# A change to a kernel

A Trainium2 kernel in Tile for eight cores. Each change is traced through the code before it is run; then its result is given, and at the end why.

## The reference

~~~python
import math
import jax, jax.numpy as jnp
from jax import lax
import numpy as np
D_MODEL = 1024
BATCH = 1
SEQ = 1024
DEPTH = 1
PLE_DIM = 256
N_DIFF_HEADS = 8
DIFF_HEAD_DIM = 64
DIFF_V_DIM = 2 * DIFF_HEAD_DIM
N_RET_HEADS = 4
RET_KEY_DIM = 128
RET_VAL_DIM = 2 * RET_KEY_DIM
D_FF = 4 * D_MODEL
Q_BLOCK = 128
RET_CHUNK = 128
EPS = 1e-6
DIFF_QK_W = N_DIFF_HEADS * 2 * DIFF_HEAD_DIM
DIFF_V_W = N_DIFF_HEADS * DIFF_V_DIM
RET_QK_W = N_RET_HEADS * RET_KEY_DIM
RET_V_W = N_RET_HEADS * RET_VAL_DIM
IN_SPLITS = (DIFF_QK_W, DIFF_QK_W, DIFF_V_W,
             RET_QK_W, RET_QK_W, RET_V_W, RET_V_W,
             D_MODEL, D_MODEL)
D_IN = sum(IN_SPLITS)
kernel_name = "hybrid_diffattn_retention_gated_block"
def rms_norm(x, g):
    xf = x.astype(jnp.float32)
    y = xf * lax.rsqrt(jnp.mean(xf * xf, axis=-1, keepdims=True) + EPS)
    return (y * g.astype(jnp.float32)).astype(x.dtype)
def alibi_slopes(n_heads):
    return 2.0 ** (-8.0 * jnp.arange(1, n_heads + 1, dtype=jnp.float32) / n_heads)
def diff_attention(q, k, v, lam):
    B, S, H, _, d = q.shape
    e = v.shape[-1]
    n_blocks = S // Q_BLOCK
    scale = d ** -0.5
    kpos = jnp.arange(S)
    slopes = alibi_slopes(H)[:, None, None, None]
    def block(i):
        start = i * Q_BLOCK
        qb = lax.dynamic_slice_in_dim(q, start, Q_BLOCK, axis=1)
        s = jnp.einsum('bqhcd,bkhcd->bhcqk', qb, k).astype(jnp.float32) * scale
        qpos = start + jnp.arange(Q_BLOCK)
        dist = (qpos[:, None] - kpos[None, :]).astype(jnp.float32)
        logits = jnp.where(dist >= 0, s - slopes * dist, -jnp.inf)
        probs = jax.nn.softmax(logits, axis=-1)
        a = probs[:, :, 0] - lam * probs[:, :, 1]
        return jnp.einsum('bhqk,bkhe->bqhe', a.astype(v.dtype), v)
    out = lax.map(block, jnp.arange(n_blocks))
    return out.transpose(1, 0, 2, 3, 4).reshape(B, S, H, e)
def retention(q, k, v):
    B, S, H, dk = q.shape
    dv = v.shape[-1]
    C = RET_CHUNK
    n_chunks = S // C
    dt = q.dtype
    log_gamma = jnp.log(1.0 - 2.0 ** (-5.0 - jnp.arange(H, dtype=jnp.float32)))
    pos = jnp.arange(C, dtype=jnp.float32)
    rel = pos[:, None] - pos[None, :]
    decay_intra = jnp.where(rel >= 0, jnp.exp(log_gamma[:, None, None] * rel), 0.0).astype(dt)
    q_decay = jnp.exp(log_gamma[None, :] * (pos[:, None] + 1.0)).astype(dt)
    k_decay = jnp.exp(log_gamma[:, None] * (C - 1.0 - pos[None, :])).astype(dt)
    chunk_decay = jnp.exp(log_gamma * C).astype(dt)
    k = k * (dk ** -0.5)
    to_chunks = lambda t: t.reshape(B, n_chunks, C, H, t.shape[-1]).transpose(1, 0, 2, 3, 4)
    qc, kc, vc = to_chunks(q), to_chunks(k), to_chunks(v)
    def step(R, inp):
        qi, ki, vi = inp
        s = jnp.einsum('bnhk,bmhk->bhnm', qi, ki) * decay_intra
        intra = jnp.einsum('bhnm,bmhv->bnhv', s, vi)
        cross = jnp.einsum('bnhk,bhkv->bnhv', qi, R) * q_decay[None, :, :, None]
        R_new = R * chunk_decay[None, :, None, None] + jnp.einsum('bmhk,bmhv,hm->bhkv', ki, vi, k_decay)
        return R_new, intra + cross
    R0 = jnp.zeros((B, H, dk, dv), dt)
    _, out = lax.scan(step, R0, (qc, kc, vc))
    return out.transpose(1, 0, 2, 3, 4).reshape(B, S, H, dv)
def setup_float32(seed: int = 0) -> dict:
    key = jax.random.key(0)
    ks = jax.random.split(key, 24)
    f32 = jnp.float32
    nrm = lambda k, shape, s: (jax.random.normal(k, shape, f32) * s)
    gain = lambda k, shape: 1.0 + 0.02 * jax.random.normal(k, shape, f32)
    L = DEPTH
    return {
        "x": nrm(ks[0], (BATCH, SEQ, D_MODEL), 1.0),
        "p": nrm(ks[1], (DEPTH, BATCH, SEQ, PLE_DIM), 1.0),
        "g_mix": gain(ks[2], (L, D_MODEL)),
        "w_in": nrm(ks[3], (L, D_MODEL, D_IN), D_MODEL ** -0.5),
        "lam_q1": nrm(ks[4], (L, DIFF_HEAD_DIM), 0.1),
        "lam_k1": nrm(ks[5], (L, DIFF_HEAD_DIM), 0.1),
        "lam_q2": nrm(ks[6], (L, DIFF_HEAD_DIM), 0.1),
        "lam_k2": nrm(ks[7], (L, DIFF_HEAD_DIM), 0.1),
        "g_diff_sub": gain(ks[8], (L, DIFF_V_DIM)),
        "g_ret_sub": gain(ks[9], (L, N_RET_HEADS, RET_VAL_DIM)),
        "w_branch_diff": nrm(ks[10], (L, DIFF_V_W, D_MODEL), DIFF_V_W ** -0.5),
        "w_branch_ret": nrm(ks[11], (L, RET_V_W, D_MODEL), RET_V_W ** -0.5),
        "w_out": nrm(ks[12], (L, D_MODEL, D_MODEL), D_MODEL ** -0.5),
        "g_mlp": gain(ks[13], (L, D_MODEL)),
        "w_ff1": nrm(ks[14], (L, D_MODEL, D_FF), D_MODEL ** -0.5),
        "w_ff2": nrm(ks[15], (L, D_FF, D_MODEL), D_FF ** -0.5),
        "g_ple": gain(ks[16], (L, D_MODEL)),
        "w_ple_gate": nrm(ks[17], (L, D_MODEL, D_MODEL), D_MODEL ** -0.5),
        "w_ple": nrm(ks[18], (L, PLE_DIM, D_MODEL), PLE_DIM ** -0.5),
        "g_final": gain(ks[19], (D_MODEL,)),
    }
def reference_float32(x, p, g_mix, w_in, lam_q1, lam_k1, lam_q2, lam_k2, g_diff_sub, g_ret_sub,
              w_branch_diff, w_branch_ret, w_out, g_mlp, w_ff1, w_ff2, g_ple, w_ple_gate,
              w_ple, g_final):
    B, S, _ = x.shape
    split_idx = list(np.cumsum(IN_SPLITS)[:-1])
    for i in range(DEPTH):
        h = rms_norm(x, g_mix[i])
        proj = h @ w_in[i]
        qa, ka, va, qr, kr, vr, gr, gate_a, gate_r = jnp.split(proj, split_idx, axis=-1)
        lam_init = 0.8 - 0.6 * math.exp(-0.3 * i)
        lam = (jnp.exp(jnp.sum(lam_q1[i] * lam_k1[i]).astype(jnp.float32))
               - jnp.exp(jnp.sum(lam_q2[i] * lam_k2[i]).astype(jnp.float32)) + lam_init)
        qa = qa.reshape(B, S, N_DIFF_HEADS, 2, DIFF_HEAD_DIM)
        ka = ka.reshape(B, S, N_DIFF_HEADS, 2, DIFF_HEAD_DIM)
        va = va.reshape(B, S, N_DIFF_HEADS, DIFF_V_DIM)
        ya = diff_attention(qa, ka, va, lam)
        ya = (rms_norm(ya, g_diff_sub[i]) * (1.0 - lam_init)).reshape(B, S, DIFF_V_W)
        qr = qr.reshape(B, S, N_RET_HEADS, RET_KEY_DIM)
        kr = kr.reshape(B, S, N_RET_HEADS, RET_KEY_DIM)
        vr = vr.reshape(B, S, N_RET_HEADS, RET_VAL_DIM)
        yr = rms_norm(retention(qr, kr, vr), g_ret_sub[i]).reshape(B, S, RET_V_W)
        yr = jax.nn.silu(gr) * yr
        mixed = (jax.nn.sigmoid(gate_a) * (ya @ w_branch_diff[i])
                 + jax.nn.sigmoid(gate_r) * (yr @ w_branch_ret[i]))
        x = x + mixed @ w_out[i]
        h2 = rms_norm(x, g_mlp[i])
        x = x + jnp.square(jax.nn.relu(h2 @ w_ff1[i])) @ w_ff2[i]
        gate_p = jax.nn.sigmoid(rms_norm(x, g_ple[i]) @ w_ple_gate[i])
        x = x + gate_p * (p[i] @ w_ple[i])
    return rms_norm(x, g_final)
_drawn_inputs = setup_float32
def setup_float32(seed=0):
    import zlib
    import numpy as np
    out = dict(_drawn_inputs(seed))
    spreads = {}
    factors = {'g_mix': 2.93,
     'lam_k1': 4.391,
     'lam_q2': 4.605,
     'g_diff_sub': 178.721,
     'g_ret_sub': 75.953,
     'g_mlp': 10.022,
     'g_ple': 200.0,
     'g_final': 22.994,
     'p': 8.0,
     'w_ple_gate': 8.0,
     'w_ple': 8.0}
    for name, (base, spread) in spreads.items():
        noise = np.random.default_rng([zlib.crc32(name.encode()), seed]).standard_normal(out[name].shape)
        drawn = base * np.exp(spread * noise) if base else spread * noise
        out[name] = __import__('jax').numpy.asarray(drawn.astype(out[name].dtype))
    for name, factor in factors.items():
        out[name] = (out[name] * factor).astype(out[name].dtype)
    return out
def setup_inputs():
    return {k: jnp.asarray(v).astype(jnp.bfloat16) for k, v in setup_float32(0).items()}
def reference(**inputs):
    out = reference_float32(**{k: v.astype(jnp.float32) for k, v in inputs.items()})
    return jax.tree.map(lambda v: v.astype(jnp.bfloat16), out)
~~~

## The kernel

This version passes the check below.

~~~python
import numpy as np
from contextlib import ExitStack
import concourse.bass as bass
import concourse.tile as tile
from concourse import mybir
F32 = mybir.dt.float32
F16 = mybir.dt.float16
BF16 = mybir.dt.bfloat16
ACT = mybir.ActivationFunctionType
ALU = mybir.AluOpType
GROUPS = [list(range(8))]
EPS = 1e-6
P = 128
NT = 8
def input_shard_spec():
    return {}
def _tables():
    f = np.float64
    ident = np.eye(P, dtype=np.float16)
    q = np.arange(P)[:, None].astype(f)
    u = np.arange(1024)[None, :].astype(f)
    bias = np.zeros((8, P, 1024), np.float16)
    for h in range(8):
        slope = 2.0 ** (-(h + 1))
        dist = q + 896 - u
        bias[h] = np.where(dist >= 0, -slope * dist, -60000.0).astype(np.float16)
    m = np.arange(P).astype(f)
    dm = np.zeros((8, P, P), np.float16)
    cst = np.zeros((8, P, 2), np.float32)
    qd = np.zeros((8, P, P), np.float32)
    for c in range(8):
        g = np.log(1.0 - 2.0 ** (-5.0 - (c // 2)))
        dm[c] = np.where(m[None, :] >= m[:, None], np.exp(-g * (m[:, None] + 1)), 0.0)
        cst[c, :, 0] = np.exp(g * (P - 1 - m))
        cst[c, :, 1] = np.exp(g * P)
        qd[c] = np.exp(g * (m + 1))[None, :]
    return ident, bias, dm, cst, qd
def kernel(tc, ins, outs):
    nc = tc.nc
    out = outs[0]
    ident_np, bias_np, dm_np, cst_np, qd_np = _tables()
    ident_d = nc.inline_tensor(ident_np, name="ident_tab")
    bias_d = nc.inline_tensor(bias_np, name="bias_tab")
    dm_d = nc.inline_tensor(dm_np, name="dm_tab")
    cst_d = nc.inline_tensor(cst_np, name="cst_tab")
    qd_d = nc.inline_tensor(qd_np, name="qd_tab")
    pid = nc.sync.partition_id()
    w_in = ins["w_in"]
    with ExitStack() as st:
        const = st.enter_context(tc.sbuf_pool(name="const", bufs=1))
        ring = st.enter_context(tc.sbuf_pool(name="ring", bufs=13))
        small = st.enter_context(tc.sbuf_pool(name="small", bufs=4))
        attn_stack = ExitStack()
        attn = attn_stack.enter_context(tc.sbuf_pool(name="attn", bufs=1))
        ps_stack = ExitStack()
        sps = ps_stack.enter_context(tc.psum_pool(name="sps", bufs=2))
        mm = ps_stack.enter_context(tc.psum_pool(name="mm", bufs=2))
        at = ps_stack.enter_context(tc.psum_pool(name="at", bufs=1))
        def slot(shape, dt=BF16):
            return ring.tile(shape, dt, name="w", tag="w")
        def load_cols(src):
            r = []
            for j in range(src.shape[1] // 512):
                t = slot([P, NT, 512])
                nc.sync.dma_start(out=t[:], in_=src[:, j * 512:(j + 1) * 512].rearrange("(k p) c -> p k c", p=P))
                r.append(t)
            return r
        def w_sec(dst, off):
            nc.sync.dma_start(
                out=dst, in_=w_in[0, :, bass.ds(off, P)].rearrange("(k p) c -> p k c", p=P)
            )
        head = pid // 2
        ident = const.tile([P, P], F16, name="ident")
        xs = [slot([P, 4, 1024]) for _ in range(2)]
        def load_x(t):
            nc.sync.dma_start(out=xs[t // 4][:, t % 4, :], in_=ins["x"][0, t * P:(t + 1) * P, :])
        load_x(0)
        load_x(1)
        grow = const.tile([40, P], BF16, name="grow")
        nc.sync.dma_start(out=ident[:], in_=ident_d[:, :])
        for j, n in enumerate(("g_mix", "g_mlp", "g_ple", "g_final", "g_ret_sub")):
            src = ins[n][:] if n == "g_final" else ins[n].rearrange("l h v -> (l h v)") if n == "g_ret_sub" else ins[n][0, :]
            nc.sync.dma_start(out=grow[j * 8:(j + 1) * 8, :], in_=src.rearrange("(k p) -> k p", p=P))
        load_x(2)
        load_x(3)
        wq = slot([P, NT, 384])
        w_sec(wq[:, :, 0:128], pid * 128)
        w_sec(wq[:, :, 128:256], pid * 128 + 1024)
        for t in range(4, 8):
            load_x(t)
        w_sec(wq[:, :, 256:384], pid * 128 + 2048)
        biasT = attn.tile([P, 1024], F16, name="biasT")
        nc.sync.dma_start(out=biasT[:], in_=bias_d[bass.ds(pid, 1), :, :].rearrange("o p f -> p (o f)"))
        lamt = const.tile([P, 4, 64], BF16, name="lamt")
        for j, n in enumerate(("lam_q1", "lam_k1", "lam_q2", "lam_k2")):
            nc.sync.dma_start(out=lamt[:, j, :], in_=ins[n][0, :].partition_broadcast(P))
        wr = slot([P, NT, 256])
        w_sec(wr[:, :, 0:128], head * 128 + 3072)
        w_sec(wr[:, :, 128:256], head * 128 + 3584)
        wv = slot([P, NT, 256])
        w_sec(wv[:, :, 0:128], pid * 128 + 4096)
        w_sec(wv[:, :, 128:256], pid * 128 + 5120)
        dmT = attn.tile([P, P], F16, name="dmT")
        nc.sync.dma_start(out=dmT[:], in_=dm_d[bass.ds(pid, 1), :, :].rearrange("o p f -> p (o f)"))
        qd = attn.tile([P, P], F32, name="qd")
        nc.sync.dma_start(out=qd[:], in_=qd_d[bass.ds(pid, 1), :, :].rearrange("o p f -> p (o f)"))
        cst = const.tile([P, 2], F32, name="cst")
        nc.sync.dma_start(out=cst[:], in_=cst_d[bass.ds(pid, 1), :, :].rearrange("o p f -> p (o f)"))
        kdec, cdec = cst[:, 0:1], cst[:, 1:2]
        gcol = const.tile([P, 1], BF16, name="gcol")
        nc.sync.dma_start(out=gcol[:], in_=ins["g_diff_sub"][0, :].rearrange("(p o) -> p o", o=1))
        hT = [ring.tile([P, NT, 512], F16, name="hT", tag="hT", bufs=2) for _ in range(2)]
        misc = slot([P, 4, 1024])
        xown, pown = misc[:, 2, :], misc[:, 3, 0:256]
        nc.sync.dma_start(out=xown, in_=ins["x"][0, bass.ds(pid * 128, 128), :])
        nc.sync.dma_start(out=pown, in_=ins["p"][0, 0, bass.ds(pid * 128, 128), :])
        wga = load_cols(w_in[0, :, 6144:7168])
        wgr = load_cols(w_in[0, :, 7168:8192])
        wpl = misc[:, 0:2, :]
        nc.sync.dma_start(out=wpl, in_=ins["w_ple"][0, :, :].rearrange("(k p) c -> p k c", p=P))
        wbr = load_cols(ins["w_branch_ret"][0, :, :])
        wbd = load_cols(ins["w_branch_diff"][0, :, :])
        wo = load_cols(ins["w_out"][0, :, :])
        wf1 = load_cols(ins["w_ff1"][0, :, :])
        wf2 = {}
        for b, fh in ((0, 0), (1, 0), (0, 1), (1, 1), (2, 0), (2, 1), (3, 0), (3, 1)):
            t = wf2[b, fh] = slot([P, 16, 256])
            nc.sync.dma_start(out=t[:], in_=ins["w_ff2"][0, fh * 2048:(fh + 1) * 2048, b * 256:(b + 1) * 256]
                              .rearrange("(k p) c -> p k c", p=P))
        wpg = load_cols(ins["w_ple_gate"][0, :, :])
        nc.scalar.preload_act_table_set("natural_log_exp_and_others")
        eps = const.tile([P, 3], F32, name="eps")
        for j, v in enumerate((EPS, EPS / 256, EPS / 65536)):
            nc.vector.memset(eps[:, j:j + 1], v)
        mhalf = const.tile([P, 1], F32, name="mhalf")
        nc.vector.memset(mhalf[:], -0.5)
        ones = const.tile([P, P], BF16, name="ones")
        nc.vector.memset(ones[:], 1.0)
        identb = const.tile([P, P], BF16, name="identb")
        nc.vector.tensor_copy(identb[:], ident[:])
        gc32 = const.tile([P, 1], F32, name="gc32")
        lprod = const.tile([P, 2, 64], F32, name="lprod")
        lsum = const.tile([P, 2], F32, name="lsum")
        lexp = const.tile([P, 2], F32, name="lexp")
        neglam = const.tile([P, 1], F32, name="neglam")
        gT = const.tile([P, 5, NT], F32, name="gT")
        pg = at.tile([P, 40], BF16, name="pg", tag="pa")
        nc.tensor.transpose(pg[:], grow[:], identb[0:40, 0:40])
        nc.vector.tensor_copy(gT[:], pg[:].rearrange("p (j k) -> p j k", k=NT))
        G_MLP, G_PLE, G_RET = 1.0 / 16, 1.0 / 256, 64.0
        nc.vector.tensor_scalar(gT[:, 1, :], gT[:, 1, :], G_MLP, None, ALU.mult)
        nc.vector.tensor_scalar(gT[:, 2, :], gT[:, 2, :], G_PLE, None, ALU.mult)
        nc.vector.tensor_scalar(gT[:, 3, :], gT[:, 3, :], G_PLE, None, ALU.mult)
        nc.vector.tensor_scalar(gT[:, 4, :], gT[:, 4, :], G_RET, None, ALU.mult)
        def rstd_to(r, ss, n, scale=1.0):
            s2 = scale * scale
            nc.vector.tensor_scalar(r, ss, s2 / n, EPS * s2, ALU.mult, ALU.add)
            nc.gpsimd.tensor_tensor(r, r, mhalf[:, 0:r.shape[1]], ALU.pow)
        def rstd_wide(r, ss, n, j=0):
            nc.scalar.activation(r, ss, ACT.Ln, scale=(1.0, G_MLP ** 2, G_PLE ** 2)[j] / n, bias=eps[:, j:j + 1])
            nc.scalar.activation(r, r, ACT.Exp, scale=-0.5)
        def rstd_of(ss, n, name):
            r = small.tile([P, 1], F32, name=name)
            rstd_to(r[:], ss, n)
            return r
        qz = attn.tile([P, 2, 1024], F16, name="qz")
        nc.gpsimd.memset(qz[64:128, 0, :], 0.0)
        nc.gpsimd.memset(qz[0:64, 1, :], 0.0)
        kT = attn.tile([P, 1024], F16, name="kT")
        vv = attn.tile([P, NT, P], F16, name="vv")
        qrT = attn.tile([P, 1024], F16, name="qrT")
        krT = attn.tile([P, 1024], F16, name="krT")
        vr = attn.tile([P, NT, P], F16, name="vr")
        sil = attn.tile([P, 1024], F16, name="sil")
        def normed(xt, h):
            sq = attn.tile([P, 1024], BF16, name="sq", tag="sq", bufs=1)
            ss = small.tile([P, 1], F32, name="ss")
            nc.scalar.activation(sq[:], xt, ACT.Square, accum_out=ss[:])
            r = rstd_of(ss[:], 1024, "r")
            nc.vector.tensor_scalar(h, xt, r[:], None, ALU.mult)
        def h_pair():
            return attn.tile([P, 2, 1024], F16, name="h", tag="lg", bufs=3)
        def start(c):
            h2 = [h_pair() for _ in range(2)]
            hs = [h2[t // 2][:, t % 2, :] for t in range(4)]
            for t in range(4):
                normed(xs[c][:, t, :], hs[t])
            for k2 in range(4):
                pool, tag = ((mm, "mm"), (at, ("pa", "po")[k2 // 2]))[k2 % 2]
                pt = pool.tile([P, 2, 512], F16, name="pt", tag=tag)
                for k in range(2):
                    for t in range(4):
                        nc.tensor.transpose(pt[:, k, t * P:(t + 1) * P],
                                            hs[t][:, (k2 * 2 + k) * P:(k2 * 2 + k + 1) * P], ident[:])
                for k in range(2):
                    kk = k2 * 2 + k
                    if k2 % 2 == 0:
                        nc.vector.tensor_scalar(hT[c][:, kk, :], pt[:, k, :], gT[:, 0, kk:kk + 1], None, ALU.mult)
                    else:
                        nc.scalar.activation(hT[c][:, kk, :], pt[:, k, :], ACT.Copy, scale=gT[:, 0, kk:kk + 1])
        def projT(w, j, c):
            ps = mm.tile([P, 512], F32, name="ps", tag="mm")
            for k in range(NT):
                nc.tensor.matmul(ps[:], w[:, k, j * P:(j + 1) * P], hT[c][:, k, :],
                                 start=(k == 0), stop=(k == NT - 1))
            return ps
        def proj_attn(c):
            cs = slice(c * 512, (c + 1) * 512)
            ps = projT(wq, 0, c)
            nc.scalar.activation(qz[0:64, 0, cs], ps[0:64, :], ACT.Copy, scale=0.125)
            nc.vector.tensor_scalar(qz[64:128, 1, cs], ps[64:128, :], 0.125, None, ALU.mult)
            ps = projT(wq, 1, c)
            nc.scalar.copy(kT[:, cs], ps[:])
            ps = mm.tile([P, 4, P], F32, name="ps", tag="mm")
            for t in range(4):
                for k in range(NT):
                    nc.tensor.matmul(ps[:, t, :], hT[c][:, k, t * P:(t + 1) * P], wq[:, k, 256:384],
                                     start=(k == 0), stop=(k == NT - 1))
            nc.vector.tensor_copy(vv[:, c * 4:c * 4 + 4, :], ps[:])
        yaT = attn.tile([P, NT, P], F16, name="yaT")
        def att_scores(i):
            n = (i + 1) * P
            l2 = small.tile([P, 2], F32, name="l2")
            pexp = []
            for c in range(2):
                lg = attn.tile([P, 1024], F32, name="lg", tag="lg", bufs=3)
                last = 3.0e38
                for n0 in range(0, n, 512):
                    n1 = min(n, n0 + 512)
                    sc = sps.tile([P, 512], F32, name="sc", tag="sc")
                    nc.tensor.matmul(sc[:, :n1 - n0], qz[:, c, i * P:(i + 1) * P], kT[:, n0:n1], start=True, stop=True)
                    mx = small.tile([P, 1], F32, name="mx", bufs=6)
                    nc.vector.tensor_tensor_reduce(
                        out=lg[:, n0:n1], in0=sc[:, :n1 - n0], in1=biasT[:, 1024 - n + n0:1024 - n + n1], scale=-1.0,
                        scalar=last, op0=ALU.add, op1=ALU.min, accum_out=mx[:])
                    last = mx[:]
                pe = attn.tile([P, 1024], F16, name="pe", tag="pe", bufs=4)
                nc.scalar.activation(pe[:, :n], lg[:, :n], ACT.Exp, scale=-1.0, bias=mx[:], accum_out=l2[:, c:c + 1])
                pexp.append(pe)
            return pexp, l2
        def att_out(i, pexp, l2):
            n = (i + 1) * P
            rec = small.tile([P, 2], F32, name="rec")
            nc.vector.reciprocal(rec[:], l2[:])
            p0, p1 = pexp
            nc.vector.tensor_scalar(p0[:, :n], p0[:, :n], rec[:, 0:1], None, ALU.mult)
            nc.vector.tensor_scalar(p1[:, :n], p1[:, :n], rec[:, 1:2], neglam[:], ALU.mult, ALU.mult)
            nc.vector.tensor_tensor(p0[:, :n], p0[:, :n], p1[:, :n], ALU.add)
            aT = attn.tile([P, NT, P], F16, name="aT", tag="aT", bufs=2)
            pa = at.tile([P, NT, P], F16, name="pa", tag="pa")
            for k in range(i + 1):
                nc.tensor.transpose(pa[:, k, :], p0[:, k * P:(k + 1) * P], ident[:])
            nc.scalar.copy(aT[:, 0:i + 1, :], pa[:, 0:i + 1, :])
            po = at.tile([P, 2, P], F32, name="po", tag="po")
            for k in range(i + 1):
                nc.tensor.matmul(po[:, 0, :], vv[:, k, :], aT[:, k, :], start=(k == 0), stop=(k == i))
            sq2 = attn.tile([P, P], BF16, name="sq2", tag="sq2", bufs=2)
            nc.scalar.activation(sq2[:], po[:, 0, :], ACT.Square)
            nc.tensor.matmul(po[:, 1, :], ones[:], sq2[:], start=True, stop=True)
            rb = attn.tile([P, P], F32, name="rb", tag="rb", bufs=2)
            rstd_wide(rb[:], po[:, 1, :], 128)
            nc.vector.scalar_tensor_tensor(yaT[:, i, :], po[:, 0, :], gc32[:], rb[:], ALU.mult, ALU.mult)
        pend = []
        def attention(i):
            if i < NT:
                pend.append((i, *att_scores(i)))
            if i == NT or len(pend) > 1:
                att_out(*pend.pop(0))
        yrT = attn.tile([P, NT, P], F16, name="yrT")
        ssr = attn.tile([P, NT, P], F32, name="ssr")
        R = attn.tile([P, NT, P], F32, name="R")
        R16 = attn.tile([P, NT, P], F16, name="R16")
        def sigmoid(ps):
            e = attn.tile([P, 512], F32, name="e", tag="e", bufs=2)
            nc.scalar.activation(e[:], ps, ACT.Exp, scale=-1.0)
            nc.vector.tensor_scalar(e[:], e[:], 1.0e30, 1.0, ALU.min, ALU.add)
            nc.scalar.activation(e[:], e[:], ACT.Ln)
            return e
        def proj_ret(c):
            cs = slice(c * 512, (c + 1) * 512)
            ps = projT(wr, 0, c)
            nc.vector.tensor_tensor(qrT[:, cs].rearrange("p (j r) -> p j r", j=4), ps[:].rearrange("p (j r) -> p j r", j=4),
                                    qd[:].unsqueeze(1).broadcast_to([P, 4, P]), ALU.mult)
            ps = projT(wr, 1, c)
            nc.scalar.activation(krT[:, cs], ps[:], ACT.Copy, scale=float(128 ** -0.5))
            ps = mm.tile([P, 4, P], F32, name="ps", tag="mm")
            for t in range(4):
                for k in range(NT):
                    nc.tensor.matmul(ps[:, t, :], hT[c][:, k, t * P:(t + 1) * P], wv[:, k, 0:128],
                                     start=(k == 0), stop=(k == NT - 1))
            nc.scalar.copy(vr[:, c * 4:c * 4 + 4, :], ps[:])
            ps = projT(wv, 1, c)
            gr = attn.tile([P, 512], F16, name="gr", tag="gr", bufs=1)
            nc.vector.tensor_scalar(gr[:], ps[:], 1.0 / G_RET, None, ALU.mult)
            e = sigmoid(ps[:])
            nc.scalar.activation(e[:], e[:], ACT.Exp, scale=-1.0)
            nc.vector.tensor_tensor(sil[:, cs], gr[:], e[:], ALU.mult)
        def retention(c):
            ps = mm.tile([P, 4, P], F32, name="ps", tag="rt")
            pk = mm.tile([P, 4, P], F16, name="pk", tag="rt")
            for j in range(4):
                cs = slice((c * 4 + j) * P, (c * 4 + j + 1) * P)
                nc.tensor.matmul(ps[:, j, :], krT[:, cs], qrT[:, cs], start=True, stop=True)
            for j in range(4):
                cs = slice((c * 4 + j) * P, (c * 4 + j + 1) * P)
                nc.tensor.transpose(pk[:, j, :], krT[:, cs], ident[:])
            s16 = attn.tile([P, 4, P], F16, name="s16", tag="s16", bufs=2)
            nc.vector.tensor_tensor(s16[:], ps[:], dmT[:].unsqueeze(1).broadcast_to([P, 4, P]), ALU.mult)
            kd = attn.tile([P, 4, P], F16, name="kd", tag="kd", bufs=2)
            nc.scalar.activation(kd[:], pk[:], ACT.Copy, scale=kdec)
            pr = mm.tile([P, 4, P], F32, name="pr", tag="rt")
            for j in range(4):
                nc.tensor.matmul(pr[:, j, :], kd[:, j, :], vr[:, c * 4 + j, :], start=True, stop=True)
            for j in range(4):
                i = c * 4 + j
                if i == NT - 1:
                    break
                if i == 0:
                    nc.vector.tensor_copy(R[:, 1, :], pr[:, 0, :])
                else:
                    nc.vector.scalar_tensor_tensor(R[:, i + 1, :], R[:, i, :], cdec, pr[:, j, :], ALU.mult, ALU.add)
            rs = slice(c * 4 + 1, min(c * 4 + 5, NT))
            nc.scalar.copy(R16[:, rs, :], R[:, rs, :])
            po = mm.tile([P, 4, P], F32, name="po", tag="rt")
            for j in range(4):
                i = c * 4 + j
                cs = slice(i * P, (i + 1) * P)
                nc.tensor.matmul(po[:, j, :], vr[:, i, :], s16[:, j, :], start=True, stop=(i == 0))
                if i > 0:
                    nc.tensor.matmul(po[:, j, :], R16[:, i, :], qrT[:, cs], start=False, stop=True)
            c4 = slice(c * 4, c * 4 + 4)
            sq4 = attn.tile([P, 4, P], BF16, name="sq4", tag="sq4", bufs=2)
            nc.scalar.activation(sq4[:], po[:], ACT.Square)
            nc.vector.tensor_tensor(yrT[:, c4, :], po[:], sil[:, c * 512:(c + 1) * 512].rearrange("p (j r) -> p j r", j=4), ALU.mult)
            p2 = mm.tile([P, 4, P], F32, name="p2", tag="rt")
            nc.tensor.matmul(p2[:], ones[:], sq4[:], start=True, stop=True)
            nc.scalar.copy(ssr[:, c4, :], p2[:])
        def a2a(*pairs):
            with tc.collective(replica_groups=GROUPS, shared_outs=[d[:] for d, _ in pairs], sems=len(pairs)) as cc:
                for sem, (dst, src) in zip(cc.sems, pairs):
                    inc = cc.remote_dma_broadcast_einops(dst[:], src[:], remote_sem=sem, rearrange="R p S f -> S p R f")
                    cc.wait_inc(sem, inc, acquire=[dst[:]])
        xT = const.tile([P, NT, P], BF16, name="xT")
        hown = attn.tile([P, NT, P], F16, name="hown")
        xg = const.tile([P, NT, P], F16, name="xg")
        def own_rows():
            pt = mm.tile([P, NT, P], BF16, name="ptx", tag="rt")
            for k in range(NT):
                nc.tensor.transpose(pt[:, k, :], xown[:, k * P:(k + 1) * P], identb[:])
            nc.vector.tensor_copy(xT[:], pt[:])
            h = h_pair()[:, 0, :]
            normed(xown, h)
            pt = mm.tile([P, NT, P], F16, name="pth", tag="rt")
            for k in range(NT):
                nc.tensor.transpose(pt[:, k, :], h[:, k * P:(k + 1) * P], ident[:])
            nc.vector.tensor_tensor(hown[:], pt[:], gT[:, 0, :].unsqueeze(2).broadcast_to([P, NT, P]), ALU.mult)
            nc.gpsimd.tensor_tensor(xg[:], xT[:], gT[:, 1, :].unsqueeze(2).broadcast_to([P, NT, P]), ALU.mult)
        start(0)
        proj_attn(0)
        start(1)
        nc.vector.tensor_scalar(gc32[:], gcol[:], 0.8, None, ALU.mult)
        for j in range(2):
            nc.vector.tensor_tensor(lprod[:, j, :], lamt[:, 2 * j, :], lamt[:, 2 * j + 1, :], ALU.mult)
        nc.vector.reduce_sum(lsum[:], lprod[:], axis=mybir.AxisListType.X)
        nc.scalar.activation(lexp[:], lsum[:], ACT.Exp)
        nc.vector.scalar_tensor_tensor(neglam[:], lexp[:, 1:2], -0.2, lexp[:, 0:1], ALU.add, ALU.subtract)
        attention(0)
        attention(1)
        proj_attn(1)
        own_rows()
        attention(2)
        attention(3)
        proj_ret(0)
        retention(0)
        attention(4)
        proj_ret(1)
        attention(5)
        retention(1)
        attention(6)
        rxy = ring.tile([P, 2, NT, P], F16, name="rxy", tag="hT", bufs=2)
        ssA = ring.tile([P, NT, P], F32, name="ssA", tag="hT", bufs=2)
        yrR, yaA = rxy[:, 0], rxy[:, 1]
        a2a((yrR, yrT), (ssA, ssr))
        attention(7)
        attention(8)
        a2a((yaA, yaT))
        sg = const.tile([P, 2, NT, P], F16, name="sg")
        for a, w in enumerate((wga, wgr)):
            for hf in range(2):
                ps = mm.tile([P, 4, P], F32, name="ps", tag="mm")
                for j in range(4):
                    for k in range(NT):
                        nc.tensor.matmul(ps[:, j, :], w[hf][:, k, j * P:(j + 1) * P], hown[:, k, :],
                                         start=(k == 0), stop=(k == NT - 1))
                d = sg[:, a, hf * 4:hf * 4 + 4, :]
                e = sigmoid(ps[:].rearrange("p j r -> p (j r)"))
                nc.scalar.activation(d, e[:].rearrange("p (j r) -> p j r", j=4), ACT.Exp, scale=-1.0)
        p16 = attn.tile([P, 256], F16, name="p16")
        nc.vector.tensor_copy(p16[:], pown)
        ppt = mm.tile([P, 2, P], F16, name="ppt", tag="rt")
        for k in range(2):
            nc.tensor.transpose(ppt[:, k, :], p16[:, k * P:(k + 1) * P], ident[:])
        pT = attn.tile([P, 2, P], F16, name="pT")
        nc.vector.tensor_copy(pT[:], ppt[:])
        hp = const.tile([P, NT, P], F16, name="hp")
        for hf in range(2):
            ps = mm.tile([P, 4, P], F32, name="ps", tag="mm")
            for j in range(4):
                n = hf * 4 + j
                for k in range(2):
                    nc.tensor.matmul(ps[:, j, :], wpl[:, k, n * P:(n + 1) * P], pT[:, k, :], start=(k == 0), stop=(k == 1))
            nc.scalar.activation(hp[:, hf * 4:hf * 4 + 4, :], ps[:], ACT.Copy, scale=0.5)
        ps_stack.close()
        attn_stack.close()
        late = st.enter_context(tc.sbuf_pool(name="late", bufs=1, reuse_waits="tile"))
        rp = st.enter_context(tc.psum_pool(name="rp", bufs=8, reuse_waits="tile"))
        def bank():
            return rp.tile([P, 512], F32, name="b", tag="b")
        def stage(w, rhs, evict, ks=6):
            pss = [bank() for _ in range(4)]
            for lo, hi in ((0, ks), (ks, NT)):
                for n in range(4):
                    for k in range(lo, hi):
                        nc.tensor.matmul(pss[n][:, 0:P], w[0][:, k, n * P:(n + 1) * P], rhs[:, k, :],
                                         start=(k == 0), stop=(k == NT - 1))
                    if hi == NT:
                        evict(n, pss[n][:, 0:P])
            for n in range(4, 8):
                ps = bank()
                for k in range(NT):
                    nc.tensor.matmul(ps[:, 0:P], w[1][:, k, (n - 4) * P:(n - 3) * P], rhs[:, k, :],
                                     start=(k == 0), stop=(k == NT - 1))
                evict(n, ps[:, 0:P])
        mr = late.tile([P, NT, P], F32, name="mr")
        m16 = late.tile([P, NT, P], F16, name="m16")
        def ev_ret(n, ps):
            nc.vector.tensor_tensor(mr[:, n, :], ps, sg[:, 1, n, :], ALU.mult)
        def ev_diff(n, ps):
            t = late.tile([P, P], F32, name="t", tag="t", bufs=3)
            nc.vector.tensor_tensor(t[:], ps, sg[:, 0, n, :], ALU.mult)
            nc.vector.tensor_tensor(m16[:, n, :], t[:], mr[:, n, :], ALU.add)
        ssH = late.tile([P, 4, P], F32, name="ssH")
        nc.vector.tensor_tensor(ssH[:], ssA[:, 0::2, :], ssA[:, 1::2, :], ALU.add)
        rstd_wide(ssH[:], ssH[:], 256)
        yrA = late.tile([P, NT, P], F16, name="yrA")
        for k in range(NT):
            nc.vector.scalar_tensor_tensor(yrA[:, k, :], yrR[:, k, :], gT[:, 4, k:k + 1], ssH[:, k // 2, :], ALU.mult, ALU.mult)
        stage(wbr, yrA, ev_ret)
        stage(wbd, yaA, ev_diff)
        x1T = late.tile([P, NT, P], F32, name="x1T")
        x1g = late.tile([P, NT, P], F16, name="x1g")
        ss1 = bank()
        def ssq_add(acc, src, n):
            sq = late.tile([P, P], BF16, name="sqb", tag="sqb", bufs=3)
            nc.scalar.activation(sq[:], src, ACT.Square)
            nc.tensor.matmul(acc, ones[:], sq[:], start=(n == 0), stop=(n == NT - 1))
        def ev_out(n, ps):
            nc.vector.scalar_tensor_tensor(x1g[:, n, :], ps, gT[:, 1, n:n + 1], xg[:, n, :], ALU.mult, ALU.add)
            nc.vector.tensor_tensor(x1T[:, n, :], ps, xT[:, n, :], ALU.add)
            ssq_add(ss1[:, 0:P], x1T[:, n, :], n)
        stage(wo, m16, ev_out)
        r1 = late.tile([P, P], F32, name="r1")
        rstd_wide(r1[:], ss1[:, 0:P], 1024, 1)
        fT = late.tile([P, 32, P], F16, name="fT")
        r1b = r1[:].unsqueeze(1).broadcast_to([P, 4, P])
        def ev_ff1(b, ps):
            u = late.tile([P, 4, P], F32, name="u", tag="u", bufs=2)
            nc.vector.tensor_tensor(u[:], ps[:].rearrange("p (j r) -> p j r", j=4), r1b, ALU.mult)
            nc.vector.scalar_tensor_tensor(fT[:, b * 4:b * 4 + 4, :], u[:], 0.0, u[:], ALU.max, ALU.mult)
        for b in range(8):
            ps = bank()
            for j in range(4):
                for k in range(NT):
                    nc.tensor.matmul(ps[:, j * P:(j + 1) * P], wf1[b][:, k, j * P:(j + 1) * P], x1g[:, k, :],
                                     start=(k == 0), stop=(k == NT - 1))
            ev_ff1(b, ps)
        x2T = late.tile([P, NT, P], F32, name="x2T")
        x2g = late.tile([P, NT, P], F16, name="x2g")
        ss2 = bank()
        def ev_ff2(n, ps):
            nc.vector.tensor_tensor(x2T[:, n, :], ps, x1T[:, n, :], ALU.add)
            nc.vector.tensor_scalar(x2g[:, n, :], x2T[:, n, :], gT[:, 2, n:n + 1], None, ALU.mult)
            ssq_add(ss2[:, 0:P], x2T[:, n, :], n)
        def ff2_half(ps, n, fh):
            w = wf2[n // 2, fh]
            for f in range(16):
                nc.tensor.matmul(ps[:, 0:P], w[:, f, (n % 2) * P:(n % 2 + 1) * P], fT[:, fh * 16 + f, :],
                                 start=(fh == 0 and f == 0), stop=(fh == 1 and f == 15))
        pss = [bank() for _ in range(4)]
        for fh in range(2):
            for n in range(4):
                ff2_half(pss[n], n, fh)
                if fh:
                    ev_ff2(n, pss[n][:, 0:P])
        for n in range(4, 8):
            ps = bank()
            ff2_half(ps, n, 0)
            ff2_half(ps, n, 1)
            ev_ff2(n, ps[:, 0:P])
        r2 = late.tile([P, P], F32, name="r2")
        rstd_wide(r2[:], ss2[:, 0:P], 1024, 2)
        nc.scalar.activation(small.tile([P, 1], F32, name="tl")[:], r2[:, 0:1], ACT.Tanh)
        x3g = late.tile([P, NT, P], F16, name="x3g")
        ss3 = bank()
        pts = [rp.tile([P, 4, P], F16, name="pt3", tag="b") for _ in range(2)]
        nc.vector.tensor_tensor(x2T[:], x2T[:], hp[:], ALU.add)
        def ev_ple(n, ps):
            u = late.tile([P, P], F32, name="gu", tag="t", bufs=3)
            nc.vector.tensor_tensor(u[:], ps, r2[:], ALU.mult)
            nc.scalar.activation(u[:], u[:], ACT.Tanh, scale=0.5)
            nc.vector.tensor_tensor(u[:], u[:], hp[:, n, :], ALU.mult)
            x3 = late.tile([P, P], F32, name="x3", tag="x3", bufs=3)
            nc.vector.tensor_tensor(x3[:], u[:], x2T[:, n, :], ALU.add)
            sq = late.tile([P, P], BF16, name="sqb", tag="sqb", bufs=3)
            nc.scalar.activation(sq[:], x3[:], ACT.Square)
            nc.tensor.matmul(ss3[:, 0:1], sq[:], ones[:, 0:1], start=(n == 0), stop=(n == NT - 1))
            nc.gpsimd.tensor_scalar(x3g[:, n, :], x3[:], gT[:, 3, n:n + 1], None, ALU.mult)
            nc.tensor.transpose(pts[n // 4][:, n % 4, :], x3g[:, n, :], ident[:])
        stage(wpg, x2g, ev_ple)
        r3 = late.tile([P, 1], F32, name="r3")
        rstd_to(r3[:], ss3[:, 0:1], 1024, G_PLE)
        yo = [late.tile([P, 512], BF16, name=f"yo{i}") for i in range(2)]
        nc.scalar.activation(yo[0][:], pts[0][:].rearrange("p j r -> p (j r)"), ACT.Copy, scale=r3[:])
        nc.vector.tensor_scalar(yo[1][:], pts[1][:].rearrange("p j r -> p (j r)"), r3[:], None, ALU.mult)
        every = [ring.tile([P, NT, 512], BF16, name="every", tag="hT", bufs=2) for _ in range(2)]
        with tc.collective(replica_groups=GROUPS, shared_outs=[e[:] for e in every], sems=2) as cc:
            for hf in range(2):
                inc = cc.remote_dma_broadcast_einops(
                    every[hf][:], yo[hf][:], remote_sem=cc.sems[hf], repeat="R p f -> S p R f")
                cc.wait_inc(cc.sems[hf], inc, acquire=[every[hf][:]])
        for hf in range(2):
            nc.sync.dma_start(out=out[0, :, hf * 512:(hf + 1) * 512].rearrange("(r p) f -> p r f", p=P), in_=every[hf][:])
~~~

## The check

Each version is built for the chip and then run in the instruction-level simulator with its race detector on. The run must end, and the outputs must be finite and agree with the reference within bounds. A version can fail by a data race, a semaphore race, a deadlock, NaN or inf, wrong values, a read of memory that it has not written, or a refusal by the build. The simulator fills memory that was never written with NaN and refuses most reads of bytes that still belong to an earlier tile. Tile gives a tile its slot at its first write; tiles of one tag take their slots in the order in which the code first writes them, while other ready work may be reordered; a deadlock over slots is found when the kernel is built. The race detector takes semaphore waits and drains, with what follows from them, as order. Queue order serves between TensorE's matmuls and transposes, except in the row-tile case below; on another engine it does not order a compute instruction's write after an earlier compute instruction's read, whatever the distance. It also counts as data races, when nothing orders them, two engines on one PSUM bank and 32-partition quadrant, reads included; two matmuls from different row tiles of one tiling mode into one bank and quadrant; and two Pool instructions in which different Q7 cores both read or both write the same 16 partitions, the cores being counted from each operand's start partition. A wait on an engine's compute instruction covers its earlier compute instructions. Most reads of SBUF or PSUM bytes last written under another tensor's name are refused, padding included.

## Change 1, to the kernel above

~~~diff
--- before.py
+++ after.py
@@ -150,7 +150,7 @@
         G_MLP, G_PLE, G_RET = 1.0 / 16, 1.0 / 256, 64.0
         nc.vector.tensor_scalar(gT[:, 1, :], gT[:, 1, :], G_MLP, None, ALU.mult)
         nc.vector.tensor_scalar(gT[:, 2, :], gT[:, 2, :], G_PLE, None, ALU.mult)
-        nc.vector.tensor_scalar(gT[:, 3, :], gT[:, 3, :], G_PLE, None, ALU.mult)
+        X3 = 1.0 / 16
         nc.vector.tensor_scalar(gT[:, 4, :], gT[:, 4, :], G_RET, None, ALU.mult)
         def rstd_to(r, ss, n, scale=1.0):
             s2 = scale * scale
@@ -383,6 +383,11 @@
         a2a((yrR, yrT), (ssA, ssr))
         attention(7)
         attention(8)
+        ssH = attn.tile([P, 4, P], F32, name="ssH", tag="e", bufs=2)
+        nc.vector.tensor_tensor(ssH[:], ssA[:, 0::2, :], ssA[:, 1::2, :], ALU.add)
+        rstd_wide(ssH[:], ssH[:], 256)
+        for k in range(NT):
+            nc.vector.scalar_tensor_tensor(yrR[:, k, :], yrR[:, k, :], gT[:, 4, k:k + 1], ssH[:, k // 2, :], ALU.mult, ALU.mult)
         a2a((yaA, yaT))
         sg = const.tile([P, 2, NT, P], F16, name="sg")
         for a, w in enumerate((wga, wgr)):
@@ -409,7 +414,7 @@
                 n = hf * 4 + j
                 for k in range(2):
                     nc.tensor.matmul(ps[:, j, :], wpl[:, k, n * P:(n + 1) * P], pT[:, k, :], start=(k == 0), stop=(k == 1))
-            nc.scalar.activation(hp[:, hf * 4:hf * 4 + 4, :], ps[:], ACT.Copy, scale=0.5)
+            nc.scalar.activation(hp[:, hf * 4:hf * 4 + 4, :], ps[:], ACT.Copy, scale=0.5 * X3)
         ps_stack.close()
         attn_stack.close()
         late = st.enter_context(tc.sbuf_pool(name="late", bufs=1, reuse_waits="tile"))
@@ -439,13 +444,7 @@
             t = late.tile([P, P], F32, name="t", tag="t", bufs=3)
             nc.vector.tensor_tensor(t[:], ps, sg[:, 0, n, :], ALU.mult)
             nc.vector.tensor_tensor(m16[:, n, :], t[:], mr[:, n, :], ALU.add)
-        ssH = late.tile([P, 4, P], F32, name="ssH")
-        nc.vector.tensor_tensor(ssH[:], ssA[:, 0::2, :], ssA[:, 1::2, :], ALU.add)
-        rstd_wide(ssH[:], ssH[:], 256)
-        yrA = late.tile([P, NT, P], F16, name="yrA")
-        for k in range(NT):
-            nc.vector.scalar_tensor_tensor(yrA[:, k, :], yrR[:, k, :], gT[:, 4, k:k + 1], ssH[:, k // 2, :], ALU.mult, ALU.mult)
-        stage(wbr, yrA, ev_ret)
+        stage(wbr, yrR, ev_ret)
         stage(wbd, yaA, ev_diff)
         x1T = late.tile([P, NT, P], F32, name="x1T")
         x1g = late.tile([P, NT, P], F16, name="x1g")
@@ -500,25 +499,36 @@
         r2 = late.tile([P, P], F32, name="r2")
         rstd_wide(r2[:], ss2[:, 0:P], 1024, 2)
         nc.scalar.activation(small.tile([P, 1], F32, name="tl")[:], r2[:, 0:1], ACT.Tanh)
+        x3 = late.tile([P, NT, P], F16, name="x3")
         x3g = late.tile([P, NT, P], F16, name="x3g")
         ss3 = bank()
         pts = [rp.tile([P, 4, P], F16, name="pt3", tag="b") for _ in range(2)]
-        nc.vector.tensor_tensor(x2T[:], x2T[:], hp[:], ALU.add)
-        def ev_ple(n, ps):
-            u = late.tile([P, P], F32, name="gu", tag="t", bufs=3)
-            nc.vector.tensor_tensor(u[:], ps, r2[:], ALU.mult)
+        nc.vector.scalar_tensor_tensor(x2T[:], x2T[:], X3, hp[:], ALU.mult, ALU.add)
+        r2b = r2[:].unsqueeze(1).broadcast_to([P, 2, P])
+        pps = []
+        for n in range(0, NT, 2):
+            ps = bank()[:, 0:256].rearrange("p (j r) -> p j r", j=2)
+            pps.append(ps)
+            for j in range(2):
+                for k in range(NT):
+                    nc.tensor.matmul(ps[:, j, :], wpg[n // 4][:, k, (n % 4 + j) * P:(n % 4 + j + 1) * P], x2g[:, k, :],
+                                     start=(k == 0), stop=(k == NT - 1))
+        for n in range(0, NT, 2):
+            n2 = slice(n, n + 2)
+            u = late.tile([P, 2, P], F32, name="gu", tag="gu", bufs=3)
+            nc.vector.tensor_tensor(u[:], pps[n // 2], r2b, ALU.mult)
             nc.scalar.activation(u[:], u[:], ACT.Tanh, scale=0.5)
-            nc.vector.tensor_tensor(u[:], u[:], hp[:, n, :], ALU.mult)
-            x3 = late.tile([P, P], F32, name="x3", tag="x3", bufs=3)
-            nc.vector.tensor_tensor(x3[:], u[:], x2T[:, n, :], ALU.add)
-            sq = late.tile([P, P], BF16, name="sqb", tag="sqb", bufs=3)
-            nc.scalar.activation(sq[:], x3[:], ACT.Square)
-            nc.tensor.matmul(ss3[:, 0:1], sq[:], ones[:, 0:1], start=(n == 0), stop=(n == NT - 1))
-            nc.gpsimd.tensor_scalar(x3g[:, n, :], x3[:], gT[:, 3, n:n + 1], None, ALU.mult)
-            nc.tensor.transpose(pts[n // 4][:, n % 4, :], x3g[:, n, :], ident[:])
-        stage(wpg, x2g, ev_ple)
+            nc.vector.tensor_tensor(u[:], u[:], hp[:, n2, :], ALU.mult)
+            nc.vector.tensor_tensor(x3[:, n2, :], u[:], x2T[:, n2, :], ALU.add)
+            sq = late.tile([P, 2, P], BF16, name="sqc", tag="sqc", bufs=3)
+            nc.scalar.activation(sq[:], x3[:, n2, :], ACT.Square)
+            for j in range(2):
+                nc.vector.tensor_scalar(x3g[:, n + j, :], x3[:, n + j, :], gT[:, 3, n + j:n + j + 1], None, ALU.mult)
+                nc.tensor.matmul(ss3[:, 0:1], sq[:, j, :], ones[:, 0:1], start=(n + j == 0), stop=(n + j == NT - 1))
+                nc.tensor.transpose(pts[n // 4][:, n % 4 + j, :], x3g[:, n + j, :], ident[:])
         r3 = late.tile([P, 1], F32, name="r3")
-        rstd_to(r3[:], ss3[:, 0:1], 1024, G_PLE)
+        nc.vector.tensor_scalar(r3[:], ss3[:, 0:1], 1.0 / 1024, EPS * X3 * X3, ALU.mult, ALU.add)
+        nc.gpsimd.tensor_tensor(r3[:], r3[:], mhalf[:], ALU.pow)
         yo = [late.tile([P, 512], BF16, name=f"yo{i}") for i in range(2)]
         nc.scalar.activation(yo[0][:], pts[0][:].rearrange("p j r -> p (j r)"), ACT.Copy, scale=r3[:])
         nc.vector.tensor_scalar(yo[1][:], pts[1][:].rearrange("p j r -> p (j r)"), r3[:], None, ALU.mult)
~~~

### Trace

1. The hunks in order.
 - Hunk 1: the scaling of `gT[:, 3, :]` by `G_PLE` goes; `X3 = 1/16` is a new Python constant.
 - Hunk 2: `ssH` moves into `attn` under tag `e`; `yrR` is rescaled in place on VectorE between the two `a2a` calls.
 - Hunk 3: `hp` is evacuated with `0.5 * X3`.
 - Hunk 4: late `ssH` and `yrA` go; `stage(wbr, yrR, ev_ret)`.
 - Hunk 5: the gate stage becomes four two-column banks, then a paired loop; `x3` is one F16 tile; new tags `gu`, `sqc`; `x3g` moves from Pool to VectorE; the `r3` formula is inlined.

2. Scale algebra. The new `x2T` is `X3*x2 + hp`, with `hp = 0.5*X3*ple`. Then `u = tanh(0.5*g)*hp`, so `x3 = X3*(x2 + 0.5*ple*(1+tanh))`, which is `X3*(x2 + sigmoid(g)*ple)`. `r3 = (ss3/1024 + EPS*X3*X3)^-0.5` equals 1/X3 times the true reciprocal root. With `x3g = x3*g_final`, the output is `x3*g_final*r3`, and X3 cancels. `gT[:, 3, :]` must therefore be the plain gain, and it is: the `tensor_copy` into `gT[:]` writes all five rows.

3. F16 range. Does the unscaled `g_final` (about 23) overflow `x3g`? The `ple` term has spread about 8*8 = 64 and `x2` of order a hundred or more, so `x3` before scaling may reach somewhat under a thousand. Divided by 16 that is about 60, times about 25 gives about 1500, far below 65504. `hp` has spread about 2. `sq` is bf16. F16 rounding of `x3` costs about 5e-4 relative, small beside a bf16 output.

4. Tag `e`. `ssH` is [P,4,P] F32, 2048 bytes, the same as `e` at [P,512] F32. First writes run: e from `proj_ret(0)`, e from `proj_ret(1)`, `ssH`, then four from the gates. With bufs=2, `ssH` takes the slot of the first e, whose last reader is the `sil` multiply. The second gate e can have to wait for the release of `ssH`, whose last reader is the k=7 multiply. None of these waits on a gate tile, so there is no cycle on one core.

5. Cross-core wait. `ssH` reads `ssA` and the in-place rescale reads `yrR`; both arrive by the first `a2a`. Can VectorE stall there while peers need it? The first exchange sends `yrT` and `ssr`, both written by `retention(0)` and `retention(1)` before it. Nothing in that send depends on `ssH` or on the `yaT` exchange. If VectorE runs `ssH` before the work of `attention(7)`, it still waits only on peers' first sends. Weight loads that wait on gate matmuls now depend on this exchange through `e`, but the exchange does not depend on those loads. The engine that issues the remote DMA is not printed.

6. In-place `yrR`. Remote writes land in `rxy[:, 0]`; `cc.wait_inc(sem, inc, acquire=[dst[:]])` precedes the reads for both destinations. Could a late peer write clobber the scaled values? The wait is for the broadcast's full `inc`, and the first exchange is the only one aimed at `rxy[:, 0]`. The second writes `rxy[:, 1]`, disjoint bytes: with [P,2,NT,P] F16, half 0 is bytes 0–2047 and half 1 is 2048–4095. Each in-place instruction has the same pattern for input and output, so no shifted overlap arises. `gT[:, 4, k:k+1]` is an F32 pointer scalar; all operands start at partition 0, so the quadrant hang the Trainium skill describes for VectorE inputs is out of reach.

7. `stage(wbr, yrR, ...)`. `rhs[:, k, :]` on the view `rxy[:, 0]` has shape [P,128], as with `yaA`. The matmuls read what VectorE wrote, a cross-engine dependency Tile tracks. `every` reuses the `hT` slots only after `rxy` and `ssA` have their last readers, which are now earlier or equal in the program.

8. Space. Late loses 2048 + 2048 + 1536 bytes and gains 2048 + 3072 + 1536, net +1024. The late sum is about 45 KB against about 75 KB that closing `attn` frees, so it fits. `attn` itself gains nothing because `ssH` shares tag `e`.

9. PSUM slots, 8 in tag `b`. First writes: four ff2 banks, `ss2` with the first ff2 eviction, four more ff2 banks, then pps[0..3], `ss3`, pts[0], pts[1]. Does the early `ss3 = bank()` take a slot before pps? No; the slot comes at first write, and its first writer is the `ss3` matmul in the second loop. Living at once: 4 + 1 + 2 = 7. The ff2 banks need only their evictions, and `ss2` only `r2`. None of those needs a pps bank, so the allocation proceeds.

10. Gate indices. n=0: `wpg[0]` columns 0–127 and 128–255. n=2: columns 256–383 and 384–511. n=6: `wpg[1]`, columns 256–511. The `ps` view is 256 fp32, half a bank. The j=1 `start` clears written bits across the bank, but the j=0 group has finished and the Trainium skill says only bits are cleared, not data. So j=0 survives.

11. Paired loop. `r2b` is [P,2,P], matching `pps[n // 2]` and `u`; one operand is in PSUM. `ss3` starts at n+j=0 and stops at 7, alone in its bank, so no other `start` breaks its accumulation. `sq[:, j, :]` against `ones[:, 0:1]` gives a [128,1] row sum, the layout `r3` wants. `pts[n // 4][:, n % 4 + j, :]` for n=6 gives pts[1] slots 2 and 3. Transposes write F16 runs of 128, even and aligned. VectorE reads pps while TensorE writes `ss3` and `pts`: different tiles, different banks.

12. `x2T` in place. Its earlier readers, `x2g` and the `ssq_add` square on ScalarE, precede it in the code, so the write waits for them. The immediate X3 with an F16 `hp` is a legal scalar and tensor. `r3` is produced on VectorE from PSUM and then raised on Pool in SBUF; Pool touches no PSUM.

13. Rotating tags `gu` and `sqc` have three slots for four trips. n=6 reuses n=0's slots; their readers are the n=0 `x3` add and the two `ss3` matmuls, none of which needs n=6. That closes without a cycle.

14. Weighing. No fault was followed to a failure. The riskiest new access is the in-place write of `yrR`, a buffer peers write; `cc.wait_inc(sem, inc, acquire=[dst[:]])` closes it, together with the disjoint halves of `rxy`. Residual risk lies in unprinted collective behaviour for a buffer rewritten between exchanges. The forecast is a pass.

Verdict before the run: it passes the check (chance of passing: 86 in 100).

### Result

The version passed the check.

## Why change 1 passed

A near version gave wrong values:

~~~text
AssertionError: relative error 1.499991e+01 > 2e-2
assert 14.999906011790912 < 0.02
~~~

From that version to this one:

~~~diff
--- before.py
+++ after.py
@@ -382,4 +382,6 @@
         yrR, yaA = rxy[:, 0], rxy[:, 1]
         a2a((yrR, yrT), (ssA, ssr))
+        attention(7)
+        attention(8)
         ssH = attn.tile([P, 4, P], F32, name="ssH", tag="e", bufs=2)
         nc.vector.tensor_tensor(ssH[:], ssA[:, 0::2, :], ssA[:, 1::2, :], ALU.add)
@@ -387,6 +389,4 @@
         for k in range(NT):
             nc.vector.scalar_tensor_tensor(yrR[:, k, :], yrR[:, k, :], gT[:, 4, k:k + 1], ssH[:, k // 2, :], ALU.mult, ALU.mult)
-        attention(7)
-        attention(8)
         a2a((yaA, yaT))
         sg = const.tile([P, 2, NT, P], F16, name="sg")
@@ -528,5 +528,6 @@
                 nc.tensor.transpose(pts[n // 4][:, n % 4 + j, :], x3g[:, n + j, :], ident[:])
         r3 = late.tile([P, 1], F32, name="r3")
-        rstd_to(r3[:], ss3[:, 0:1], 1024, X3)
+        nc.vector.tensor_scalar(r3[:], ss3[:, 0:1], 1.0 / 1024, EPS * X3 * X3, ALU.mult, ALU.add)
+        nc.gpsimd.tensor_tensor(r3[:], r3[:], mhalf[:], ALU.pow)
         yo = [late.tile([P, 512], BF16, name=f"yo{i}") for i in range(2)]
         nc.scalar.activation(yo[0][:], pts[0][:].rearrange("p j r -> p (j r)"), ACT.Copy, scale=r3[:])
~~~

The easiest place to break was the scale carried through the tail. `hp` and `x2T` now hold values times `X3` = 1/16, so `x3` is already scaled and `ss3` carries `X3` squared. The code's rule is that the factor must enter the root once. The line `nc.vector.tensor_scalar(r3[:], ss3[:, 0:1], 1.0 / 1024, EPS * X3 * X3, ALU.mult, ALU.add)` scales only the epsilon, so `r3` is 1/X3 times the true reciprocal root and X3 cancels in `x3g * r3`.

The near version called `rstd_to(r3[:], ss3[:, 0:1], 1024, X3)`, which multiplies the sum by `s2 / n` again. Its root is X3 too small a second time, so `r3` is 16 times too large and the output is 16 times the reference: a relative error of 15, which matches 1.499991e+01.

In the kernel before change 1 the same helper was right, because `x3` was unscaled there and `G_PLE` sat on `gT[:, 3, :]`, outside the sum.

The in-place write of `yrR` is kept safe by `cc.wait_inc(sem, inc, acquire=[dst[:]])`: this core's later reads and writes of that buffer wait for the full count.

The trace in hindsight. The forecast was right. Step 2 decided it: it derived that `ss3` carries the factor squared, that `r3` is 1/X3 times the true root, and that X3 cancels, which is the point on which the near version failed. Recounted: the late pool changes by 6656 − 5632 = +1024 bytes, the tag `b` tiles live at once in the gate stage are 4 + 1 + 2 = 7, and the halves of `rxy` are 2048 bytes each. Step 5 left the issuing engine open and step 14 left collective behaviour open; the run shows only that neither makes this version fail in the simulator; it does not name the engine, and on a chip it was not run.

To carry over. When a change moves a scale factor from a gain onto the values that are also squared and summed for a norm, check that the reciprocal root no longer multiplies the sum by that factor squared and that only its epsilon is scaled.
